# A change to a kernel

A Trainium2 kernel in Tile for eight cores. Each change is traced through the code before it is run; then its result is given, and at the end why.

## The reference

~~~python
import math
import jax, jax.numpy as jnp
from jax import lax
import numpy as np
D_MODEL = 1024
BATCH = 1
SEQ = 1024
DEPTH = 1
RET_WIDTH = D_MODEL
RET_HEADS = 8
RET_HEAD_DIM = RET_WIDTH // RET_HEADS
RET_CHUNK = 128
ROPE_BASE = 10000.0
LRU_WIDTH = D_MODEL
LRU_BLOCKS = 8
LRU_BLOCK_DIM = LRU_WIDTH // LRU_BLOCKS
LRU_C = 8.0
CONV_WIDTH = 4
MIX_WIDTH = RET_WIDTH + LRU_WIDTH
IN_SPLITS = (RET_WIDTH, 2 * RET_WIDTH, 3 * RET_WIDTH, 4 * RET_WIDTH, 4 * RET_WIDTH + LRU_WIDTH)
IN_WIDTH = 4 * RET_WIDTH + 2 * LRU_WIDTH
NORM_EPS = 1e-6
kernel_name = "hybrid_retention_rglru_parallel_heads"
def rms_norm(x, g):
    x32 = x.astype(jnp.float32)
    y = x32 * lax.rsqrt(jnp.mean(x32 * x32, axis=-1, keepdims=True) + NORM_EPS)
    return (y * g.astype(jnp.float32)).astype(x.dtype)
def rotary(x):
    T, d = x.shape[1], x.shape[-1]
    inv_freq = ROPE_BASE ** (-jnp.arange(0, d, 2, dtype=jnp.float32) / d)
    ang = jnp.arange(T, dtype=jnp.float32)[:, None] * inv_freq[None, :]
    cos = jnp.cos(ang)[None, :, None, :]
    sin = jnp.sin(ang)[None, :, None, :]
    x1, x2 = x[..., : d // 2], x[..., d // 2:]
    return jnp.concatenate([x1 * cos - x2 * sin, x1 * sin + x2 * cos], axis=-1)
def chunkwise_retention(q, k, v):
    B, T, H, d = q.shape
    C = RET_CHUNK
    nc = T // C
    log_g = jnp.log1p(-jnp.exp2(-5.0 - jnp.arange(H, dtype=jnp.float32)))
    idx = jnp.arange(C, dtype=jnp.float32)
    rel = idx[:, None] - idx[None, :]
    decay_mat = jnp.where(rel[None] >= 0,
                          jnp.exp(jnp.maximum(rel, 0.0)[None] * log_g[:, None, None]), 0.0)
    zeta = jnp.exp((C - 1 - idx)[None, :] * log_g[:, None])
    xi = jnp.exp((idx + 1)[None, :] * log_g[:, None])
    chunk_decay = jnp.exp(C * log_g)
    qc = q.reshape(B, nc, C, H, d)
    kc = k.reshape(B, nc, C, H, d)
    vc = v.reshape(B, nc, C, H, d)
    scores = jnp.einsum('bnqhd,bnkhd->bnhqk', qc, kc) * decay_mat[None, None]
    intra = jnp.einsum('bnhqk,bnkhe->bnqhe', scores, vc)
    kv = jnp.einsum('bnkhd,hk,bnkhe->nbhde', kc, zeta, vc)
    def step(state, kv_n):
        new_state = chunk_decay[None, :, None, None] * state + kv_n
        return new_state, state
    _, prev_states = lax.scan(step, jnp.zeros((B, H, d, d), jnp.float32), kv)
    prev_states = jnp.moveaxis(prev_states, 0, 1)
    cross = jnp.einsum('bnqhd,bnhde->bnqhe', qc, prev_states) * xi.T[None, None, :, :, None]
    return (intra + cross).reshape(B, T, H, d)
def group_norm_heads(o):
    mu = jnp.mean(o, axis=-1, keepdims=True)
    var = jnp.mean(jnp.square(o - mu), axis=-1, keepdims=True)
    return (o - mu) * lax.rsqrt(var + NORM_EPS)
def causal_depthwise_conv(x, w, b):
    T = x.shape[1]
    xp = jnp.pad(x, ((0, 0), (CONV_WIDTH - 1, 0), (0, 0)))
    out = b[None, None, :]
    for j in range(CONV_WIDTH):
        out = out + xp[:, j:j + T, :] * w[j][None, None, :]
    return out
def block_diag_linear(x, w, b):
    B, T, _ = x.shape
    xb = x.reshape(B, T, LRU_BLOCKS, LRU_BLOCK_DIM)
    y = jnp.einsum('btni,nio->btno', xb, w) + b[None, None]
    return y.reshape(B, T, LRU_WIDTH)
def rg_lru(x, gate_a_w, gate_a_b, gate_x_w, gate_x_b, lru_lambda):
    r = jax.nn.sigmoid(block_diag_linear(x, gate_a_w, gate_a_b))
    i = jax.nn.sigmoid(block_diag_linear(x, gate_x_w, gate_x_b))
    log_a = -LRU_C * r * jax.nn.softplus(-lru_lambda)[None, None, :]
    a = jnp.exp(log_a)
    mult = jnp.sqrt(jnp.maximum(1.0 - jnp.exp(2.0 * log_a), 0.0))
    b = mult * (i * x)
    def combine(left, right):
        a_l, b_l = left
        a_r, b_r = right
        return a_l * a_r, a_r * b_l + b_r
    _, h = lax.associative_scan(combine, (a, b), axis=1)
    return h
def setup_float32(seed: int = 0) -> dict:
    key = jax.random.key(0)
    ks = jax.random.split(key, 14)
    f32 = jnp.float32
    x = jax.random.normal(ks[0], (BATCH, SEQ, D_MODEL), f32)
    norm_in_g = 1.0 + 0.05 * jax.random.normal(ks[1], (D_MODEL,), f32)
    w_in = jax.random.normal(ks[2], (D_MODEL, IN_WIDTH), f32) * D_MODEL ** -0.5
    conv_w = jax.random.normal(ks[3], (CONV_WIDTH, LRU_WIDTH), f32) * CONV_WIDTH ** -0.5
    conv_b = 0.01 * jax.random.normal(ks[4], (LRU_WIDTH,), f32)
    gate_a_w = jax.random.normal(ks[5], (LRU_BLOCKS, LRU_BLOCK_DIM, LRU_BLOCK_DIM), f32) * LRU_BLOCK_DIM ** -0.5
    gate_a_b = 0.01 * jax.random.normal(ks[6], (LRU_BLOCKS, LRU_BLOCK_DIM), f32)
    gate_x_w = jax.random.normal(ks[7], (LRU_BLOCKS, LRU_BLOCK_DIM, LRU_BLOCK_DIM), f32) * LRU_BLOCK_DIM ** -0.5
    gate_x_b = 0.01 * jax.random.normal(ks[8], (LRU_BLOCKS, LRU_BLOCK_DIM), f32)
    a_c = jax.random.uniform(ks[9], (LRU_WIDTH,), f32, minval=0.9, maxval=0.999)
    a0 = a_c ** (1.0 / LRU_C)
    lru_lambda = jnp.log(a0) - jnp.log1p(-a0)
    w_out = jax.random.normal(ks[10], (MIX_WIDTH, D_MODEL), f32) * MIX_WIDTH ** -0.5
    norm_out_g = 1.0 + 0.05 * jax.random.normal(ks[11], (D_MODEL,), f32)
    return {"x": x, "norm_in_g": norm_in_g, "w_in": w_in, "conv_w": conv_w, "conv_b": conv_b,
            "gate_a_w": gate_a_w, "gate_a_b": gate_a_b, "gate_x_w": gate_x_w, "gate_x_b": gate_x_b,
            "lru_lambda": lru_lambda, "w_out": w_out, "norm_out_g": norm_out_g}
def reference_float32(x, norm_in_g, w_in, conv_w, conv_b, gate_a_w, gate_a_b, gate_x_w, gate_x_b,
              lru_lambda, w_out, norm_out_g):
    B, T, _ = x.shape
    f32 = jnp.float32
    h = x
    for _layer in range(DEPTH):
        xn = rms_norm(h, norm_in_g)
        proj = jnp.einsum('btd,de->bte', xn, w_in).astype(f32)
        q, k, v, g_ret, x_lru, g_lru = jnp.split(proj, IN_SPLITS, axis=-1)
        q = rotary(q.reshape(B, T, RET_HEADS, RET_HEAD_DIM))
        k = rotary(k.reshape(B, T, RET_HEADS, RET_HEAD_DIM)) * RET_HEAD_DIM ** -0.5
        v = v.reshape(B, T, RET_HEADS, RET_HEAD_DIM)
        o_ret = group_norm_heads(chunkwise_retention(q, k, v)).reshape(B, T, RET_WIDTH)
        y_ret = o_ret * jax.nn.silu(g_ret)
        xc = causal_depthwise_conv(x_lru, conv_w.astype(f32), conv_b.astype(f32))
        o_lru = rg_lru(xc, gate_a_w.astype(f32), gate_a_b.astype(f32), gate_x_w.astype(f32),
                       gate_x_b.astype(f32), lru_lambda.astype(f32))
        y_lru = o_lru * jax.nn.silu(g_lru)
        mixed = jnp.concatenate([y_ret, y_lru], axis=-1).astype(x.dtype)
        h = h + jnp.einsum('bte,ed->btd', mixed, w_out)
    return rms_norm(h, norm_out_g)
_drawn_inputs = setup_float32
def setup_float32(seed=0):
    import zlib
    import numpy as np
    out = dict(_drawn_inputs(seed))
    spreads = {}
    factors = {'conv_b': 2.954, 'gate_a_b': 64.0, 'gate_x_b': 64.0}
    for name, (base, spread) in spreads.items():
        noise = np.random.default_rng([zlib.crc32(name.encode()), seed]).standard_normal(out[name].shape)
        drawn = base * np.exp(spread * noise) if base else spread * noise
        out[name] = __import__('jax').numpy.asarray(drawn.astype(out[name].dtype))
    for name, factor in factors.items():
        out[name] = (out[name] * factor).astype(out[name].dtype)
    return out
def setup_inputs():
    return {k: jnp.asarray(v).astype(jnp.bfloat16) for k, v in setup_float32(0).items()}
def reference(**inputs):
    out = reference_float32(**{k: v.astype(jnp.float32) for k, v in inputs.items()})
    return jax.tree.map(lambda v: v.astype(jnp.bfloat16), out)
~~~

## The kernel

This version passes the check below. Parts that the changes do not touch are left out, as marked.

~~~python
import numpy as np
import ml_dtypes
import concourse.bass as bass
import concourse.tile as tile
from concourse import mybir
F32 = mybir.dt.float32
BF = mybir.dt.bfloat16
ALU = mybir.AluOpType
ACT = mybir.ActivationFunctionType
ALL = ("core_a", "core_b", "hbm")
T = 1024
D = 1024
C = 128
P = 256
PIECES = [(0, 256), (256, 256), (512, 256), (768, 128), (896, 128)]
NP = len(PIECES)
NT = P // C
NB = T // P
M0 = P // 8
EPS = 1e-6
STRIDE = 9.0
# ... lines 22 to 28 stand in the diff
class Op:
# ... lines 30 to 36 stand in the diff
            users[d].append(o)
    path = {}
    def down(o):
        if o.name not in path:
            path[o.name] = o.lead + o.dur + o.tail + LAT + max([down(u) for u in users[o.name]], default=0.0)
        return path[o.name]
    rank = {o.name: bias[o.p] - down(o) + RANK.get(o.name, 0.0) for o in ops}
    slot_time = {k: [0.0] * v for k, v in slots.items()}
    engine = {e: start for e in "PADGM"}
    wait = {o.name: len(o.deps) for o in ops}
    when = {o.name: o.lead for o in ops}
    ready = [o for o in ops if not o.deps]
    out, pe_ops = [], []
    while ready:
        best = None
        for o in ready:
            t = when[o.name]
            if o.alloc:
                free = slot_time[o.alloc.split(":")[0]]
# ... lines 56 to 62 left out
        _, o, t = best
        ready.remove(o)
        if o.alloc:
            free = slot_time[o.alloc.split(":")[0]]
# ... lines 67 to 81 left out
        if o.fn is not None:
            out.append((t, len(out), o.fn))
    if warm is not None:
        pe_ops.sort()
        for (t0, d), (t1, _) in zip(pe_ops, pe_ops[1:]):
            a, b = max(t0 + d, warm[1]()), t1 - 0.15
            if b - a > 0.3:
                out.append((a, len(out), lambda k=int((b - a) / 0.21): warm[0](k)))
    out.sort(key=lambda e: e[:2])
    return [e[2] for e in out]
def input_shard_spec():
    return {
        "conv_w": (None, ALL),
        "conv_b": (ALL,),
        "gate_a_w": (ALL, None, None),
        "gate_a_b": (ALL, None),
# ... lines 98 to 105 stand in the diff
    inv = 10000.0 ** (-np.arange(0, C, 2, dtype=np.float64) / C)
    ang = np.arange(T, dtype=np.float64)[None, :] * inv[:, None]
    cos = np.concatenate([np.cos(ang), np.cos(ang)], 0)
    sin = np.concatenate([np.sin(ang), -np.sin(ang)], 0)
# ... lines 110 to 112 left out
    i = np.arange(P)
    scale = C ** -0.5
    dec = np.zeros((8, C, NT * (NT + 1) // 2 * C + P))
# ... lines 116 to 132 left out
def kernel(tc, ins, outs):
# ... lines 134 to 139 left out
    NSC = dec_np.shape[2] - P
    with (
        tc.sbuf_pool(name="const", bufs=1) as cp,
        tc.sbuf_pool(name="work", bufs=2) as wp,
        tc.psum_pool(name="ps", bufs=1) as pp,
    ):
        x_sb = cp.tile([C, 2, D], BF, name="x_sb")
        xo = cp.tile([(NB - 1) * M0, D], BF, name="xo")
        wg = cp.tile([C, 8, 6, C], BF, name="wg")
# ... lines 149 to 164 stand in the diff
        gin = cp.tile([C, 8], BF, name="gin")
        nb = cp.tile([C, 2], F32, name="nb")
        sp = cp.tile([C, 2], F32, name="sp")
# ... lines 168 to 179 stand in the diff
        xv = x[0].rearrange("(t p) d -> p t d", p=C)
        wv = ins["w_in"].rearrange("(k p) (s c) -> p k s c", p=C, s=6)
        S = [dict() for _ in PIECES]
        G = {}
        def row(name):
# ... lines 185 to 197 stand in the diff
            nc.scalar.dma_start(out=x_sb[:, 0, :], in_=xv[:, 0, :])
            nc.scalar.dma_start(out=x_sb[:, 1, :], in_=xv[:, 1, :])
            nc.scalar.dma_start(out=prow[:], in_=ins["norm_in_g"].rearrange("(k p) -> k p", p=C))
            nc.scalar.preload_act_table_set("natural_log_exp_and_others")
            nc.sync.dma_start(
                out=xo[:],
                in_=x[0].rearrange("(q r i) d -> q r i d", q=NB, r=8)[1:, bass.ds(pid, 1), :, :])
            load_w(4)
            nc.sync.dma_start(out=prow2[0:4, :], in_=ins["conv_w"][:, :])
            load_w(0)
            nc.sync.dma_start(out=prow2[7:8, :], in_=row("lru_lambda"))
            load_w(1)
# ... lines 210 to 219 stand in the diff
                                    fill=0.0, base=0, channel_multiplier=1)
            nc.gpsimd.dma_start(out=prow2[4:5, :], in_=row("conv_b"))
            nc.gpsimd.dma_start(out=prow2[5:6, :], in_=ins["gate_a_b"][:, :])
            nc.gpsimd.dma_start(out=prow2[6:7, :], in_=ins["gate_x_b"][:, :])
            nc.vector.memset(wide[:], 0.0)
            nc.vector.memset(ones[:], 1.0 / C)
            nc.vector.memset(eps[:], EPS)
            nc.vector.memset(one[:], 1.0)
            nc.vector.memset(xl[:, 0:3], 0.0)
            pw = pp.tile([C, 512], F32, name="ph", bufs=1)
            def warm(k):
# ... lines 231 to 237 stand in the diff
            HD = D // 2
            def rstd(i, n=C, bias=eps):
                nc.scalar.activation(rs[i][:n], ss[i][:n], ACT.Ln, bias=bias[:n], scale=1.0 / D)
                nc.scalar.activation(rs[i][:n], rs[i][:n], ACT.Exp, scale=-0.5)
            def tr(i, n=C, tag="pj", bufs=3):
                pt = [pp.tile([C, 8, C], BF, name=tag, bufs=bufs), None]
                pt[1] = pt[0] if i == 2 else pp.tile([C, 8, C], BF, name="pgt", bufs=2)
                for k in range(8):
                    nc.tensor.transpose(pt[k // KD][:, k, :n], xs[i][:n, k * C:(k + 1) * C], ident[:n, :n])
                return pt
            def evac(i, pt):
                nc.vector.tensor_tensor(xn0[0][:, :, i * C:(i + 1) * C], pt[0][:, 0:KD, :],
                                        gin[:, 0:KD].unsqueeze(2).broadcast_to([C, KD, C]), op=ALU.mult)
# ... lines 251 to 273 stand in the diff
        def proj(p, s, dst):
            t0, n = PIECES[p]
            b, o = t0 // P, t0 % P
            for k in range(8):
# ... lines 278 to 285 stand in the diff
        def piece(cc, p):
            t0, n = PIECES[p]
            nt = n // C
            tsl = slice(t0, t0 + n)
            H = C // 2
            Q = S[p]
            def ps(name, shape, bufs):
                return pp.tile(shape, F32, name=name, bufs=bufs)
            def sb(name, shape, dt=F32):
                Q[name] = wp.tile(shape, dt, name=name)
                return Q[name]
            def xl_proj():
                Q["px"] = ps("pj", [C, n], 3)
                if p == 0:
                    for t in range(nt):
# ... lines 301 to 306 left out
            def xl_evac():
                nc.scalar.activation(xl[:, 3 + t0:3 + t0 + n], Q["px"][:], ACT.Copy)
            def qk_proj():
                Q["pq"] = ps("pj", [C, 2, n], 3)
                proj(p, 0, Q["pq"][:, 0, :])
            def k_proj():
                proj(p, 1, Q["pq"][:, 1, :])
            def qk_evac():
                nc.scalar.activation(sb("qk", [C, 2, n], BF)[:], Q["pq"][:], ACT.Copy)
            def conv():
                cv = sb("cv", [C, n])
                nc.vector.tensor_scalar(cv[:], xl[:, t0:t0 + n], pf[:, 8:9], pf[:, 12:13], op0=ALU.mult, op1=ALU.add)
                sb("xc", [C, n], BF)
                for j in range(1, 4):
                    dst = cv if j < 3 else Q["xc"]
# ... lines 322 to 331 stand in the diff
                    nc.tensor.matmul(Q["pg"][:, i, :], lhsT=gw[:, i, :], rhs=Q["xc"][:], start=True, stop=True)
            def eg_exp():
                sb("eg", [C, 2, n])
                for i in range(2):
                    nc.scalar.activation(Q["eg"][:, i, :], Q["pg"][:, i, :], ACT.Exp, bias=nb[:, i:i + 1], scale=-1.0)
            def rope_a():
                rb, qk = sb("rb", [C, 2, n], BF), Q["qk"]
                nc.vector.tensor_tensor(rb[:H], qk[H:], rope[H:, 1:2, tsl].broadcast_to([H, 2, n]), op=ALU.mult)
                nc.vector.tensor_tensor(rb[H:], qk[:H], rope[:H, 1:2, tsl].broadcast_to([H, 2, n]), op=ALU.mult)
            def rope_b():
                eng = nc.gpsimd if POOL_ROPE[p] else nc.vector
                eng.tensor_tensor(sb("ra", [C, 2, n], BF)[:], Q["qk"][:], rope[:, 0:1, tsl].broadcast_to([C, 2, n]), op=ALU.mult)
            def rope_c():
                nc.vector.tensor_tensor(Q["ra"][:], Q["ra"][:], Q["rb"][:], op=ALU.add)
            def qx():
                if p > 0:
                    nc.gpsimd.tensor_tensor(sb("qx", [C, n], BF)[:], Q["ra"][:, 0, :], dec[:, NSC:NSC + n], op=ALU.mult)
            def eg_clamp():
                clamp(Q["eg"][:])
# ... lines 351 to 363 stand in the diff
                for j in range(nt):
                    w = n - j * C
                    nc.tensor.matmul(Q["psc"][:, off:off + w], lhsT=Q["ra"][:, 1, j * C:(j + 1) * C],
                                     rhs=Q["ra"][:, 0, j * C:n], start=True, stop=True)
                    off += w
                Q["off"] = off
            def kT():
                if p < NP - 1:
                    Q["pk"] = pp.tile([C, 8, C], BF, name="ps", bufs=1)
                    for j in range(nt):
                        nc.tensor.transpose(Q["pk"][:, j, :], Q["ra"][:, 1, j * C:(j + 1) * C], ident[:])
            def decay():
                nc.vector.tensor_tensor(sb("sc", [C, Q["off"]], BF)[:], Q["psc"][:], dec[:, 0:Q["off"]], op=ALU.mult)
            def kz():
                if p < NP - 1:
# ... lines 379 to 384 left out
            def o_mm():
                Q["po"] = ps("po", [C, 2, n], 1)
                po = Q["po"]
                if p > 0:
                    nc.tensor.matmul(po[:, 0, :], lhsT=S[p - 1]["sb"][:], rhs=Q["qx"][:], start=True, stop=False)
# ... lines 390 to 411 left out
                    nc.vector.tensor_copy(sb("sb", [C, C], BF)[:], state[:])
# ... lines 413 to 431 left out
            def scan():
# ... lines 433 to 435 left out
                nc.vector.tensor_tensor_scan(sb("h", [C, n])[:], Q["a"][:], Q["m"][:], init, op0=ALU.mult, op1=ALU.add)
            def o_sq():
                nc.scalar.activation(sb("o2", [C, n], BF)[:], Q["po"][:, 0, :], ACT.Square)
            def var_mm():
                nc.tensor.matmul(Q["po"][:, 1, :], lhsT=ones[:], rhs=Q["o2"][:], start=True, stop=True)
            def var_ln():
                nc.scalar.activation(sb("lv", [C, n])[:], Q["po"][:, 1, :], ACT.Ln, bias=eps[:])
            def tg_exp():
                nc.scalar.activation(sb("tg", [C, 2, n])[:], Q["pgt"][:], ACT.Exp, scale=-1.0)
            def tg_clamp():
                clamp(Q["tg"][:])
            def tg_ln():
                nc.scalar.activation(Q["tg"][:], Q["tg"][:], ACT.Ln)
            def gl_exp():
                nc.scalar.activation(Q["tg"][:, 1, :], Q["tg"][:, 1, :], ACT.Exp, scale=-1.0)
# ... lines 451 to 458 stand in the diff
                nc.scalar.activation(Q["lv"][:], Q["lv"][:], ACT.Exp, scale=-1.0)
# ... lines 460 to 465 stand in the diff
            def act(w, bias=0):
                return 0.09 + w / 1200 + 0.094 * bias
            def dve(w, rate=1.0):
                return 0.08 + w / (960 * rate)
            def mm(cols):
                return 0.000512 * cols
            pj = 8 * mm(n)
            xr = "xn%d" % (t0 // P)
            offw = nt * (nt + 1) // 2 * C
            last = p == NP - 1
            prev = p - 1
            L = []
            def op(fn, eng, dur, deps, alloc=None, free=(), extra=()):
                L.append(Op(f"{fn.__name__}.{p}", eng, dur, [f"{d}.{p}" for d in deps] + list(extra), fn, p,
                            alloc, free))
# ... lines 481 to 486 left out
            op(gates, "P", 2 * mm(n), ["conv"], "pj:pg")
            op(eg_exp, "A", 2 * act(n, 1), ["gates"], free=["pj:pg"])
            op(eg_clamp, "D", dve(2 * n, 2), ["eg_exp"])
            op(eg_ln, "A", act(2 * n), ["eg_clamp"])
            op(r_exp, "A", act(n), ["eg_ln"])
            op(a_exp, "A", act(n, 1), ["r_exp"], extra=["par2"])
            op(m_sq, "G", 0.1 + n / 440, ["a_exp"])
            op(m_one, "D", dve(n, 2), ["m_sq"])
            op(m_ln, "A", act(n), ["m_one"])
            op(m_mix, "D", dve(n), ["m_ln"])
            op(m_exp2, "A", act(n), ["m_mix"])
            op(u_mul, "G", 0.1 + n / 440, ["m_exp2"])
            op(scan, "D", dve(2 * n), ["u_mul", "a_exp"], extra=[f"scan.{prev}"] if p else [])
            op(rope_a, "D", 2 * dve(2 * n, 2), ["qk_evac"], extra=["rope0"])
# ... lines 501 to 510 stand in the diff
            op(gl_proj, "P", pj, ["gr_proj"], extra=[xr, "w5"])
            op(tg_exp, "A", act(2 * n), ["gl_proj"])
            op(tg_clamp, "D", dve(2 * n, 2), ["tg_exp"])
            op(tg_ln, "A", act(2 * n), ["tg_clamp"])
            op(gl_exp, "A", act(n), ["tg_ln"])
            op(gl_mul, "D", dve(n), ["gl_exp"])
            op(y_lru, "G", 0.1 + n / 440, ["gl_mul", "scan"])
            op(o_mm, "P", mm(offw + n), ["v_evac", "decay", "qx"], "po:po", extra=[f"st_cast.{prev}"] if p else [])
            if not last:
                op(kT, "P", mm(n), ["rope_c"], "ps:pk")
                op(kz, "D", nt * 0.19, ["kT"], free=["ps:pk"])
                op(kv_mm, "P", mm(n), ["kz", "v_evac"], "ps:pkv")
                op(kv_upd, "D", 0.26, ["kv_mm"], free=["ps:pkv"], extra=[f"st_cast.{prev}"] if p else [])
                op(st_cast, "D", 0.14, ["kv_upd"])
            op(o_sq, "A", act(n), ["o_mm"])
            op(var_mm, "P", mm(n), ["o_sq"])
            op(var_ln, "A", act(n, 1), ["var_mm"])
            op(e_mix, "D", dve(n), ["var_ln", "tg_ln"])
# ... lines 529 to 543 stand in the diff
                    Q["left"] = [len(YW[p])] * nt
                first = Q["left"][t] == len(YW[p])
# ... lines 546 to 569 stand in the diff
                nc.scalar.activation(Q["st"][:], Q["st"][:], ACT.Ln, bias=eps[:], scale=1.0 / D)
# ... lines 571 to 593 stand in the diff
                Op(f"fsum.{p}", "D", 0.09, [f"hx.{p}"], fsum, p),
                Op(f"frs.{p}", "A", 0.45, [f"fsum.{p}"], frs, p),
                Op(f"fmul.{p}", "D", 0.4 * nt, [f"frs.{p}"], fmul, p),
                Op(f"outx.{p}", "M", 1.56 * f, [f"fmul.{p}"], None, p, lead=1.0, tail=1.0),
            ]
            return L
        def setup(cc, H):
            def own_a():
                nc.scalar.activation(H["xs"][2][:H["no"]], xo[:], ACT.Square, accum_out=H["ss"][2][:H["no"]])
                H["rstd"](2, H["no"])
            def own_b():
                nc.vector.tensor_scalar(H["xs"][2][:H["no"]], xo[:], H["rs"][2][:H["no"]], None, op0=ALU.mult)
            def own_c():
                G["pt2"] = H["tr"](2, H["no"])[0]
            def own_d():
                for b in range(1, NB):
                    nc.vector.tensor_tensor(xns[b][:], G["pt2"][:, :, (b - 1) * M0:b * M0],
                                            gin[:].unsqueeze(2).broadcast_to([C, 8, M0]), op=ALU.mult)
            def own_e():
                exchange(cc, xnb[1], xns[1], cc.sems[1])
                nc.gpsimd.dma_start(out=rope[:, :, P:T], in_=rope_d[:, :, P:T])
# ... lines 615 to 629 stand in the diff
                nc.scalar.activation(sp[:, 0:1], pf[:, 15:16], ACT.Abs)
                nc.scalar.activation(sp[:, 0:1], sp[:, 0:1], ACT.Exp, scale=-1.0)
                nc.scalar.activation(sp[:, 0:1], sp[:, 0:1], ACT.Ln, bias=one[:])
            def par_d():
                nc.vector.tensor_tensor(csp[:], sp[:, 0:1], sp[:, 1:2], op=ALU.add)
                nc.vector.tensor_scalar(csp[:], csp[:], -8.0, None, op0=ALU.mult)
# ... lines 636 to 642 stand in the diff
                Op("own_c", "P", 0.45, ["own_b"], own_c, 0, "pj:pt2"),
                Op("own_d", "D", 1.02, ["own_c"], own_d, 0, None, ["pj:pt2"]),
                Op("own_e", "G", 3.0, ["own_d"], own_e, 0),
                ev("dma0", 13.4),
# ... lines 647 to 653 stand in the diff
                Op("wo", "-", 0.0, ["wox"], None, 0),
                Op("par_a", "P", 0.05, ["p2"], par_a, 0, "ps:pp2"),
                Op("par_b", "D", 0.45, ["par_a"], par_b, 0, None, ["ps:pp2"]),
                Op("par", "-", 0.0, ["par_b"], None, 0),
                Op("par_c", "A", 0.7, ["par_b"], par_c, 0),
                Op("par_d", "D", 0.5, ["par_c"], par_d, 0),
                Op("par2", "-", 0.0, ["par_d"], None, 0),
            ]
        with tc.collective(replica_groups=[list(range(8))], sems=NB + 2 * NP + 1,
                           shared_outs=[t[:] for t in xnb[1:] + sum(yall, []) + hall]) as cc, tc.manual_schedule():
            H = head()
            ops = setup(cc, H)
            for p in range(NP):
                ops += piece(cc, p) + outp(cc, p)
# ... lines 668 to 670 left out
            bias = {}
# ... lines 672 to 675 left out
            tail = {}
            def warm(k):
                if "pw" not in tail:
                    tail["pw"] = pp.tile([C, 2, P], F32, name="pgt", bufs=2)
                for _ in range(k):
                    nc.tensor.matmul(tail["pw"][:, 0, :], lhsT=ones[:], rhs=wide[:, 0:P], start=True, stop=True)
            times = {}
            for fn in schedule(ops, bias, {"pj": 3, "ps": 1, "po": 1, "pgt": 2, "ph": 1},
                               warm=(warm, lambda: times[f"y_ret2.{NP - 2}"] + 0.5), times=times):
                fn()
~~~

## The check

Each version is built for the chip and then run in the instruction-level simulator with its race detector on. The run must end, and the outputs must be finite and agree with the reference within bounds. A version can fail by a data race, a semaphore race, a deadlock, NaN or inf, wrong values, a read of memory that it has not written, or a refusal by the build. The simulator fills memory that was never written with NaN and refuses most reads of bytes that still belong to an earlier tile. Tile gives a tile its slot at its first write; tiles of one tag take their slots in the order in which the code first writes them, while other ready work may be reordered; a deadlock over slots is found when the kernel is built.

## Change 1, to the kernel above

~~~diff
--- before.py
+++ after.py
@@ -22,7 +22,9 @@
 POOL_ROPE = [True, True, True, False, False]
 RANK = {}
 EARLY = [False] * NP
+SPLIT = [n == P for _, n in PIECES]
 YW = [(2,)] * (NP - 1) + [(1, 1)]
+START = 6.9
 LAT = 0.13
 ALPHA = 0.0
 KD = 5
@@ -30,7 +32,7 @@
     def __init__(self, name, eng, dur, deps, fn, p, alloc=None, free=(), lead=0.0, tail=0.0):
         self.name, self.eng, self.dur, self.deps, self.fn, self.p = name, eng, dur, deps, fn, p
         self.alloc, self.free, self.lead, self.tail = alloc, list(free), lead, tail
-def schedule(ops, bias, slots, start=7.5, warm=None, times=None):
+def schedule(ops, bias, slots, start=START, warm=None, times=None):
     users = {o.name: [] for o in ops}
     for o in ops:
         for d in o.deps:
@@ -98,8 +100,8 @@
         "gate_x_w": (ALL, None, None),
         "gate_x_b": (ALL, None),
         "lru_lambda": (ALL,),
-        "w_out": (None, ALL),
-        "norm_out_g": (ALL,),
+        "w_out": (None, ("core_b", "hbm")),
+        "norm_out_g": (("core_b", "hbm"),),
     }
 def _tables():
     half = C // 2
@@ -149,16 +151,20 @@
         rope = cp.tile([C, 2, T], BF, name="rope")
         dec = cp.tile([C, NSC + P], BF, name="dec")
         vec = cp.tile([C, NT + 2], F32, name="vec")
-        wo = cp.tile([C, 16, C], BF, name="wo")
+        wo = cp.tile([C, 16, 2 * C], BF, name="wo")
+        wo2 = cp.tile([C, 16, C], BF, name="wo2")
         gw = cp.tile([C, 2, C], BF, name="gw")
-        xres = cp.tile([C, 8, C], BF, name="xres")
-        gout = cp.tile([C, C], BF, name="gout")
+        xres = cp.tile([C, sum(SPLIT), 2 * C], BF, name="xres")
+        xres2 = cp.tile([C, NP - sum(SPLIT), C], BF, name="xres2")
+        gout = cp.tile([C, 2 * C], BF, name="gout")
+        gout2 = cp.tile([C, C], BF, name="gout2")
+        wvc = cp.tile([C, 8, C], BF, name="wvc")
+        wvm = cp.tile([C, 8], F32, name="wvm")
         prow = cp.tile([8, C], BF, name="prow")
         prow2 = cp.tile([8, C], BF, name="prow2")
         ident = cp.tile([C, C], BF, name="ident")
         ones = cp.tile([C, C], BF, name="ones")
         wide = cp.tile([C, 512], BF, name="wide")
-        cmat = cp.tile([C, C], BF, name="cmat")
         eps = cp.tile([C, 1], F32, name="eps")
         one = cp.tile([C, 1], F32, name="one")
         pf = cp.tile([C, 16], F32, name="pf")
@@ -168,12 +174,13 @@
         csp = cp.tile([C, 1], F32, name="csp")
         state = cp.tile([C, C], F32, name="state")
         xl = cp.tile([C, 3 + T], BF, name="xl")
-        ysend = [[cp.tile([C, w * n], BF, name=f"ysend{p}_{i}") for i, w in enumerate(YW[p])]
-                 for p, (_, n) in enumerate(PIECES)]
-        yall = [[cp.tile([C, 8, w * n], BF, name=f"yall{p}_{i}") for i, w in enumerate(YW[p])]
+        ysend = [[cp.tile([C, 8, 2, n // 2] if SPLIT[p] else [C, w * n], BF, name=f"ysend{p}_{i}")
+                  for i, w in enumerate(YW[p])] for p, (_, n) in enumerate(PIECES)]
+        yall = [[cp.tile([C, 8, n if SPLIT[p] else w * n], BF, name=f"yall{p}_{i}") for i, w in enumerate(YW[p])]
                 for p, (_, n) in enumerate(PIECES)]
-        hsend = [cp.tile([C, n // 2 + n // C], F32, name=f"hsend{p}") for p, (_, n) in enumerate(PIECES)]
-        hall = [cp.tile([C, 8, n // 2 + n // C], F32, name=f"hall{p}") for p, (_, n) in enumerate(PIECES)]
+        HS = [1 if SPLIT[p] else n // C for p, (_, n) in enumerate(PIECES)]
+        hsend = [cp.tile([C, n // 2 + HS[p]], F32, name=f"hsend{p}") for p, (_, n) in enumerate(PIECES)]
+        hall = [cp.tile([C, 8, n // 2 + HS[p]], F32, name=f"hall{p}") for p, (_, n) in enumerate(PIECES)]
         xn0 = [cp.tile([C, w, P], BF, name=f"xn0{i}") for i, w in enumerate((KD, 8 - KD))]
         xns = [None] + [cp.tile([C, 8, M0], BF, name=f"xns{b}") for b in range(1, NB)]
         xnb = [None] + [cp.tile([C, 8, 8, M0], BF, name=f"xnb{b}") for b in range(1, NB)]
@@ -185,13 +192,20 @@
             return ins[name].rearrange("(o c) -> o c", o=1)
         pid = nc.sync.partition_id()
         pid_g = nc.gpsimd.partition_id()
+        pid_v = nc.vector.partition_id()
         def load_w(s):
             nc.sync.dma_start(out=wg[:, :, s, :], in_=wv[:, :, s, bass.ds(pid * C, C)])
         def exchange(cc, dst, src, sem):
             d, f = dst[:], src[:]
+            if len(f.shape) == 4:
+                inc = cc.remote_dma_broadcast_einops(d, f.rearrange("p s i f -> p s (i f)"), remote_sem=sem,
+                                                     rearrange="R p S f -> S p R f")
+                cc.wait_inc(sem, inc, acquire=[dst[:]])
+                return
             if len(f.shape) == 3:
-                d = d.rearrange("p r k i -> p r (k i)")
-                f = f.rearrange("p k i -> p (k i)")
+                inc = cc.remote_dma_broadcast_einops(d, f, remote_sem=sem, repeat="R p k i -> S p k R i")
+                cc.wait_inc(sem, inc, acquire=[dst[:]])
+                return
             inc = cc.remote_dma_broadcast_einops(d, f, remote_sem=sem, repeat="R p f -> S p R f")
             cc.wait_inc(sem, inc, acquire=[dst[:]])
         def head():
@@ -210,10 +224,10 @@
             nc.sync.dma_start(out=gw[:, 0, :], in_=ins["gate_a_w"][0])
             nc.sync.dma_start(out=gw[:, 1, :], in_=ins["gate_x_w"][0])
             nc.sync.dma_start(out=rope[:, :, 0:P], in_=rope_d[:, :, 0:P])
-            load_w(2)
+            load_w(3)
             nc.sync.dma_start(out=dec[:], in_=dec_d[bass.ds(pid, 1), :, :].rearrange("o p f -> p (o f)"))
             nc.sync.dma_start(out=vec[:], in_=vec_d[bass.ds(pid, 1), :, :].rearrange("o p f -> p (o f)"))
-            load_w(3)
+            load_w(2)
             load_w(5)
             nc.gpsimd.memset(ident[:], 1.0)
             nc.gpsimd.affine_select(ident[:], ident[:], pattern=[[-1, C]], compare_op=ALU.is_equal,
@@ -231,7 +245,7 @@
                 for _ in range(k):
                     nc.tensor.matmul(pw[:], lhsT=ones[:], rhs=wide[:], start=True, stop=True)
             warm(9)
-            ss = [cp.tile([C, 1], F32, name=f"ss{i}") for i in range(4)]
+            ss = [cp.tile([C, 1], F32, name=f"ss{i}") for i in range(6)]
             rs = [cp.tile([C, 1], F32, name=f"rs{i}") for i in range(3)]
             xs = [cp.tile([C, D], BF, name=f"xs{i}") for i in range(3)]
             no = (NB - 1) * M0
@@ -251,23 +265,25 @@
                 for k in range(KD, 8):
                     nc.scalar.activation(xn0[1][:, k - KD, i * C:(i + 1) * C], pt[1][:, k, :], ACT.Copy,
                                          scale=pf[:, k:k + 1])
-            nc.scalar.activation(xs[0][:], x_sb[:, 0, :], ACT.Square, accum_out=ss[0][:])
-            rstd(0)
+            def sumsq(i, src, j, n=C):
+                nc.vector.scalar_tensor_tensor(xs[i][:n, HD:], src[:, HD:], 1.0, src[:, HD:],
+                                               op0=ALU.mult, op1=ALU.mult, accum_out=ss[j][:n])
+                nc.vector.tensor_scalar(ss[j][:n], ss[j][:n], 1.0 / D, EPS, op0=ALU.mult, op1=ALU.add)
+                nc.scalar.activation(xs[i][:n, :HD], src[:, :HD], ACT.Square, accum_out=ss[i][:n])
+            sumsq(0, x_sb[:, 0, :], 4)
+            rstd(0, bias=ss[4])
             ppar = pp.tile([C, 8], BF, name="ps", bufs=1)
             nc.tensor.transpose(ppar[:], prow[:], ident[:8, :8])
-            nc.vector.scalar_tensor_tensor(xs[1][:, HD:], x_sb[:, 1, HD:], 1.0, x_sb[:, 1, HD:],
-                                           op0=ALU.mult, op1=ALU.mult, accum_out=ss[3][:])
-            nc.vector.tensor_scalar(ss[3][:], ss[3][:], 1.0 / D, EPS, op0=ALU.mult, op1=ALU.add)
-            nc.scalar.activation(xs[1][:, :HD], x_sb[:, 1, :HD], ACT.Square, accum_out=ss[1][:])
+            sumsq(1, x_sb[:, 1, :], 3)
             nc.vector.tensor_scalar(xs[0][:], x_sb[:, 0, :], rs[0][:], None, op0=ALU.mult)
             nc.vector.tensor_copy(pf[:, 0:8], ppar[:])
             nc.vector.tensor_copy(gin[:], pf[:, 0:8])
             rstd(1, bias=ss[3])
             pt0 = tr(0)
-            warm(2)
+            warm(1)
             nc.vector.tensor_scalar(xs[1][:], x_sb[:, 1, :], rs[1][:], None, op0=ALU.mult)
             pt1 = tr(1)
-            warm(3)
+            warm(1)
             evac(0, pt0)
             evac(1, pt1)
             return dict(rstd=rstd, tr=tr, xs=xs, ss=ss, rs=rs, no=no)
@@ -278,8 +294,7 @@
                 if b == 0:
                     rhs, d = xn0[k // KD][:, k % KD, o:o + n], dst
                 else:
-                    rhs = xnb[b][:, o // M0:(o + n) // M0, k, :]
-                    d = dst.rearrange("c (r i) -> c r i", i=M0)
+                    rhs, d = xnb[b][:, k, :, :].rearrange("c r i -> c (r i)")[:, o:o + n], dst
                 nc.tensor.matmul(d, lhsT=wg[:, k, s, :], rhs=rhs, start=(k == 0), stop=(k == 7))
         def clamp(e):
             nc.vector.tensor_scalar(e, e, 2.0 ** 60, 1.0, op0=ALU.min, op1=ALU.add)
@@ -322,10 +337,15 @@
                     nc.vector.scalar_tensor_tensor(dst[:], xl[:, t0 + j:t0 + j + n], pf[:, 8 + j:9 + j], cv[:],
                                                    op0=ALU.mult, op1=ALU.add)
             def v_proj():
-                Q["pv"] = ps("pj", [C, 2, n], 3)
-                proj(p, 2, Q["pv"][:, 0, :])
-            def vf_evac():
-                nc.scalar.activation(sb("vf", [C, n], BF)[:], Q["pv"][:, 0, :], ACT.Copy)
+                Q["pv"] = ps("pj", [C, nt, C], 3)
+                b, o = t0 // P, t0 % P
+                for t in range(nt):
+                    for k in range(8):
+                        if b == 0:
+                            lhsT = xn0[k // KD][:, k % KD, o + t * C:o + (t + 1) * C]
+                        else:
+                            lhsT = xnb[b][:, k, :, :].rearrange("c r i -> c (r i)")[:, o + t * C:o + (t + 1) * C]
+                        nc.tensor.matmul(Q["pv"][:, t, :], lhsT=lhsT, rhs=wvc[:, k, :], start=(k == 0), stop=(k == 7))
             def gates():
                 Q["pg"] = ps("pj", [C, 2, n], 3)
                 for i in range(2):
@@ -351,13 +371,8 @@
             def gr_proj():
                 Q["pgt"] = ps("pgt", [C, 2, n], 2)
                 proj(p, 3, Q["pgt"][:, 0, :])
-            def v_center():
-                for t in range(nt):
-                    nc.tensor.matmul(Q["pv"][:, 1, t * C:(t + 1) * C], lhsT=Q["vf"][:, t * C:(t + 1) * C],
-                                     rhs=cmat[:], start=True, stop=True)
             def v_evac():
-                sb("v", [C, nt, C], BF)
-                nc.vector.tensor_copy(Q["v"][:].rearrange("c t e -> c (t e)"), Q["pv"][:, 1, :])
+                nc.scalar.activation(sb("v", [C, nt, C], BF)[:], Q["pv"][:], ACT.Copy)
             def scores():
                 Q["psc"] = ps("ps", [C, nt * (nt + 1) // 2 * C], 1)
                 off = 0
@@ -451,8 +466,21 @@
             def gl_mul():
                 nc.vector.tensor_tensor(Q["tg"][:, 1, :], Q["pgt"][:, 1, :], Q["tg"][:, 1, :], op=ALU.mult)
             def y_lru():
+                if SPLIT[p]:
+                    nc.gpsimd.tensor_tensor(ysend[p][0][:, 0:5:4, 1, :], half(Q["h"][:]), half(Q["tg"][:, 1, :]),
+                                            op=ALU.mult)
+                    return
                 dst = ysend[p][-1]
                 nc.gpsimd.tensor_tensor(dst[:, dst.shape[1] - n:], Q["h"][:], Q["tg"][:, 1, :], op=ALU.mult)
+            def half(ap):
+                return ap.rearrange("c (g i) -> c g i", g=2)
+            def dup(i):
+                v = ysend[p][0][:].rearrange("c (g s) i f -> c g s i f", g=2)
+                nc.vector.tensor_copy(v[:, :, 1:4, i, :], v[:, :, 0:1, i, :].broadcast_to([C, 2, 3, n // 2]))
+            def dup_l():
+                dup(1)
+            def dup_r():
+                dup(0)
             def e_mix():
                 nc.vector.scalar_tensor_tensor(Q["lv"][:], Q["lv"][:], 0.5, Q["tg"][:, 0, :], op0=ALU.mult, op1=ALU.add)
             def e_exp():
@@ -460,6 +488,10 @@
             def y_ret():
                 nc.vector.tensor_tensor(Q["lv"][:], Q["pgt"][:, 0, :], Q["lv"][:], op=ALU.mult)
             def y_ret2():
+                if SPLIT[p]:
+                    nc.vector.tensor_tensor(ysend[p][0][:, 0:5:4, 0, :], half(Q["po"][:, 0, :]), half(Q["lv"][:]),
+                                            op=ALU.mult)
+                    return
                 nc.vector.tensor_tensor(ysend[p][0][:, 0:n], Q["po"][:, 0, :], Q["lv"][:], op=ALU.mult)
             def send(i):
                 exchange(cc, yall[p][i], ysend[p][i], cc.sems[NB + 2 * NP if i else NB + p])
@@ -501,10 +533,8 @@
             op(rope_b, *(("G", 0.1 + n / 220) if POOL_ROPE[p] else ("D", dve(2 * n, 2))), ["qk_evac"])
             op(rope_c, "D", 0.1 + dve(2 * n, 2), ["rope_a", "rope_b"])
             op(qx, "G", 0.1 + n / 480 if p else 0.0, ["rope_c"])
-            op(v_proj, "P", pj, [], "pj:pv", extra=[xr, "w2"])
-            op(vf_evac, "A", act(n), ["v_proj"])
-            op(v_center, "P", mm(n), ["vf_evac"], extra=["par"])
-            op(v_evac, "D", dve(n), ["v_center"], free=["pj:pv"])
+            op(v_proj, "P", pj, [], "pj:pv", extra=[xr, "wvc"])
+            op(v_evac, "A", act(n), ["v_proj"], free=["pj:pv"])
             op(scores, "P", mm(offw), ["rope_c"], "ps:psc")
             op(decay, "D", dve(offw), ["scores"], free=["ps:psc"])
             op(gr_proj, "P", pj, [], "pgt:pgt", extra=[xr, "w3"])
@@ -529,15 +559,27 @@
             op(e_exp, "A", act(n), ["e_mix"])
             op(y_ret, "D", dve(n), ["e_exp"])
             op(y_ret2, "D", dve(n), ["y_ret"], free=["po:po", "pgt:pgt"], extra=[f"gl_mul.{p}"])
+            if SPLIT[p]:
+                op(dup_l, "D", 0.33, ["y_lru"])
+                op(dup_r, "D", 0.33, ["y_ret2"])
             for i, w in enumerate(YW[p]):
-                src = [["y_ret2", "y_lru"]] if len(YW[p]) == 1 else [["y_ret2"], ["y_lru"]]
+                src = [["dup_r", "dup_l"] if SPLIT[p] else ["y_ret2", "y_lru"]] if len(YW[p]) == 1 else [["y_ret2"], ["y_lru"]]
                 L.append(Op(f"send{i}.{p}", "G", 0.1, [f"{k}.{p}" for k in src[i]], lambda i=i: send(i), p))
-                L.append(Op(f"yx{i}.{p}", "M", 1.46 * w * n / P, [f"send{i}.{p}"], None, p, lead=0.5, tail=0.35))
+                L.append(Op(f"yx{i}.{p}", "M", 1.46 * (1 if SPLIT[p] else w) * n / P, [f"send{i}.{p}"], None, p, lead=0.5, tail=0.35))
             return L
         def outp(cc, p):
             t0, n = PIECES[p]
             nt = n // C
             Q = S[p]
+            npc = sum(SPLIT[:p]) if SPLIT[p] else p - sum(SPLIT[:p])
+            def mm2(j):
+                if "ph" not in Q:
+                    Q["ph"] = pp.tile([C, 2 * C], F32, name="ph", bufs=1)
+                    nc.tensor.matmul(Q["ph"][:], lhsT=ident[:], rhs=xres[:, npc, :], start=True, stop=False)
+                for k in range(4 * j, 4 * j + 4):
+                    for i in range(2):
+                        nc.tensor.matmul(Q["ph"][:], lhsT=yall[p][0][:, k, i * C:(i + 1) * C], rhs=wo[:, 8 * i + k, :],
+                                         start=False, stop=(k == 7 and i == 1))
             def mm(t, i):
                 if "ph" not in Q:
                     Q["ph"] = pp.tile([C, nt, C], F32, name="ph", bufs=1)
@@ -546,24 +588,35 @@
                 Q["left"][t] -= 1
                 dst = Q["ph"][:, t, :]
                 if first:
-                    nc.tensor.matmul(dst, lhsT=ident[:], rhs=xres[:, t0 // C + t, :], start=True, stop=False)
+                    nc.tensor.matmul(dst, lhsT=ident[:], rhs=xres2[:, npc, :], start=True, stop=False)
                 w = YW[p][i]
                 for k in range(8 * w):
                     o = (k // 8) * n + t * C
-                    nc.tensor.matmul(dst, lhsT=yall[p][i][:, k % 8, o:o + C], rhs=wo[:, 8 * i + k, :],
+                    nc.tensor.matmul(dst, lhsT=yall[p][i][:, k % 8, o:o + C], rhs=wo2[:, 8 * i + k, :],
                                      start=False, stop=(Q["left"][t] == 0 and k == 8 * w - 1))
             def hsq():
+                if SPLIT[p]:
+                    jk = wp.tile([C, 2 * C], F32, name="jk2")
+                    nc.scalar.activation(jk[:], Q["ph"][:], ACT.Square, accum_out=hsend[p][:, n // 2:n // 2 + 1])
+                    return
                 for t in range(nt):
                     jk = wp.tile([C, C], F32, name="jk")
                     nc.scalar.activation(jk[:], Q["ph"][:, t, :], ACT.Square,
                                          accum_out=hsend[p][:, n // 2 + t:n // 2 + t + 1])
             def hg():
+                if SPLIT[p]:
+                    nc.vector.tensor_tensor(hsend[p][:, 0:n // 2].bitcast(BF), Q["ph"][:], gout[:], op=ALU.mult)
+                    return
                 hb16 = hsend[p][:, 0:n // 2].bitcast(BF).rearrange("p (t c) -> p t c", t=nt)
-                nc.vector.tensor_tensor(hb16, Q["ph"][:], gout[:].unsqueeze(1).broadcast_to([C, nt, C]), op=ALU.mult)
+                nc.vector.tensor_tensor(hb16, Q["ph"][:], gout2[:].unsqueeze(1).broadcast_to([C, nt, C]), op=ALU.mult)
             def hsend_x():
                 exchange(cc, hall[p], hsend[p], cc.sems[NB + NP + p])
             def fsum():
                 Q["st"] = wp.tile([C, nt], F32, name="st")
+                if SPLIT[p]:
+                    nc.vector.tensor_reduce(Q["st"][:], hall[p][:, :, n // 2:].rearrange("p (g c) t -> p g (c t)", g=2),
+                                            axis=mybir.AxisListType.X, op=ALU.add)
+                    return
                 nc.vector.tensor_reduce(Q["st"][:], hall[p][:, :, n // 2:].rearrange("p r t -> p t r"),
                                         axis=mybir.AxisListType.X, op=ALU.add)
             def frs():
@@ -571,23 +624,31 @@
                 nc.scalar.activation(Q["st"][:], Q["st"][:], ACT.Exp, scale=-0.5)
             def fmul():
                 ot = wp.tile([C, nt, D], BF, name="ot")
-                for t in range(nt):
+                for g in range(2 if SPLIT[p] else 0):
+                    nc.vector.tensor_scalar(ot[:, g, :].rearrange("p (r c) -> p r c", r=4),
+                                            hall[p][:, 4 * g:4 * g + 4, 0:n // 2].bitcast(BF),
+                                            Q["st"][:, g:g + 1], None, op0=ALU.mult)
+                for t in range(0 if SPLIT[p] else nt):
                     nc.vector.tensor_scalar(
-                        ot[:, t, :].rearrange("p (r c) -> p r c", r=8),
-                        hall[p][:, :, t * C // 2:(t + 1) * C // 2].bitcast(BF),
+                        ot[:, t, :].rearrange("p (c g e) -> p c g e", c=4, g=2),
+                        hall[p][:, :, t * C // 2:(t + 1) * C // 2].bitcast(BF).rearrange("p (g c) e -> p c g e", g=2),
                         Q["st"][:, t:t + 1], None, op0=ALU.mult)
                 nc.sync.dma_start(out=out[0, t0:t0 + n, :].rearrange("(t p) c -> p t c", p=C), in_=ot[:])
             f = n / P
             L = []
             done = []
-            for t in range(nt):
+            for j in range(2 if SPLIT[p] else 0):
+                L.append(Op(f"om0{j}.{p}", "P", 1.07, ["om00." + str(p)] if j else [f"yx0.{p}", "wo"],
+                            lambda j=j: mm2(j), p, None if j else "ph:ph"))
+                done = [f"om0{j}.{p}"]
+            for t in range(0 if SPLIT[p] else nt):
                 for i, w in enumerate(YW[p]):
                     al = "ph:ph" if t == 0 and i == 0 else None
-                    dep = [f"yx{i}.{p}", "wo"] + ([f"om00.{p}"] if not al else [])
+                    dep = [f"yx{i}.{p}", "wo2"] + ([f"om00.{p}"] if not al else [])
                     L.append(Op(f"om{t}{i}.{p}", "P", 0.56 * w, dep, lambda t=t, i=i: mm(t, i), p, al))
                     done.append(f"om{t}{i}.{p}")
             L += [
-                Op(f"hsq.{p}", "A", 0.3 * nt, done, hsq, p),
+                Op(f"hsq.{p}", "A", 0.4 if SPLIT[p] else 0.3 * nt, done, hsq, p),
                 Op(f"hg.{p}", "D", 0.08 + n / 960, [f"hsq.{p}"] if EARLY[p] else done, hg, p, None, ["ph:ph"]),
                 Op(f"hsx.{p}", "G", 0.1, [f"hsq.{p}", f"hg.{p}"], hsend_x, p),
                 Op(f"hx.{p}", "M", 1.48 * f, [f"hsx.{p}"], None, p, lead=0.5, tail=0.3),
@@ -615,15 +676,28 @@
                 exchange(cc, xnb[2], xns[2], cc.sems[2])
                 nc.gpsimd.dma_start(out=wo[:], in_=ins["w_out"].rearrange("(k p) c -> p k c", p=C))
                 exchange(cc, xnb[3], xns[3], cc.sems[3])
-                nc.gpsimd.dma_start(out=xres[:], in_=xv[:, :, bass.ds(pid_g * C, C)])
-                nc.gpsimd.dma_start(out=gout[:], in_=row("norm_out_g").broadcast_to([C, C]))
+                nc.gpsimd.dma_start(out=gout[:], in_=row("norm_out_g").broadcast_to([C, 2 * C]))
+                c, g = pid_g % 4, pid_g // 4
+                xq = x[0].rearrange("(q p) d -> p q d", p=C)
+                for i in range(sum(SPLIT)):
+                    nc.gpsimd.dma_start(out=xres[:, i, :],
+                                        in_=xq[:, bass.ds(g + 2 * i, 1), bass.ds(c * (2 * C), 2 * C)])
+                nc.gpsimd.dma_start(out=xres2[:], in_=xq[:, 2 * sum(SPLIT):, bass.ds(c * (2 * C) + g * C, C)])
+            def wo_half():
+                nc.vector.tensor_copy(wo2[:], wo[:, :, bass.ds((pid_v // 4) * C, C)])
+            def gout_half():
+                nc.vector.tensor_copy(gout2[:], gout[:, bass.ds((pid_v // 4) * C, C)])
+            def wv_mean():
+                nc.vector.tensor_reduce(wvm[:], wg[:, :, 2, :], axis=mybir.AxisListType.X, op=ALU.add)
+            def wv_sub():
+                nc.vector.scalar_tensor_tensor(wvc[:], wvm[:].unsqueeze(2).broadcast_to([C, 8, C]), -1.0 / C,
+                                               wg[:, :, 2, :], op0=ALU.mult, op1=ALU.add)
             def par_a():
                 ppar2 = pp.tile([C, 8], BF, name="ps", bufs=1)
                 nc.tensor.transpose(ppar2[:], prow2[:], ident[:8, :8])
                 G["pp2"] = ppar2
             def par_b():
                 nc.vector.tensor_copy(pf[:, 8:16], G["pp2"][:])
-                nc.vector.tensor_scalar(cmat[:], ident[:], 1.0 / C, None, op0=ALU.subtract)
                 nc.vector.tensor_scalar(nb[:], pf[:, 13:15], -1.0, None, op0=ALU.mult)
                 nc.vector.tensor_scalar(sp[:, 1:2], pf[:, 15:16], -1.0, 0.0, op0=ALU.mult, op1=ALU.max)
             def par_c():
@@ -636,7 +710,7 @@
             def ev(name, t):
                 return Op(name, "-", 0.0, [], None, 0, lead=t)
             return [
-                ev("xn0", 7.45), ev("h2", 7.75), ev("w4", 6.0), ev("w0", 7.5), ev("w1", 8.9), ev("w2", 11.1), ev("w3", 13.1),
+                ev("xn0", 6.95), ev("h2", 7.35), ev("w4", 6.0), ev("w0", 7.5), ev("w1", 8.9), ev("w3", 11.1), ev("w2", 13.1),
                 ev("w5", 14.5), ev("rope0", 9.6), ev("p2", 7.7),
                 Op("own_a", "A", 1.45, ["h2"], own_a, 0),
                 Op("own_b", "D", 0.4, ["own_a"], own_b, 0),
@@ -647,7 +721,13 @@
                 Op("xn1x", "M", 1.46, ["own_d", "dma0"], None, 0, lead=0.5, tail=0.35),
                 Op("xn2x", "M", 2.62, ["xn1x"], None, 0, tail=0.35),
                 Op("xn3x", "M", 4.4, ["xn2x"], None, 0, tail=0.35),
-                Op("wox", "M", 1.64, ["xn3x"], None, 0, tail=1.0),
+                Op("wox", "M", 4.4, ["xn3x"], None, 0, tail=1.0),
+                Op("wo_half", "D", 0.65, ["wox"], wo_half, 2),
+                Op("gout_half", "D", 0.12, ["wo_half"], gout_half, 2),
+                Op("wo2", "-", 0.0, ["gout_half"], None, 2),
+                Op("wv_mean", "D", 1.15, ["w2"], wv_mean, 0),
+                Op("wv_sub", "D", 1.15, ["wv_mean"], wv_sub, 0),
+                Op("wvc", "-", 0.0, ["wv_sub"], None, 0),
                 Op("xn1", "-", 0.0, ["xn1x"], None, 0),
                 Op("xn2", "-", 0.0, ["xn2x"], None, 0),
                 Op("xn3", "-", 0.0, ["xn3x"], None, 0),
~~~

### Trace

1. Hunks in diff order.
 - Constants: `SPLIT` is [T,T,T,F,F], and `START` is 6.9.
 - Sharding: `w_out` columns and `norm_out_g` go over ("core_b","hbm"), so four shards of 256.
 - Tiles: `wo` widens, and `wo2`, `xres2`, `gout2`, `wvc`, `wvm` are new. `cmat` is gone. `ysend`, `yall`, `hsend` and `hall` are reshaped.
 - `exchange`: a 4-D all-to-all branch, and a 3-D branch with layout k R i.
 - Head: the order of weight loads, six `ss`, `sumsq`, fewer warm matmuls.
 - `proj` and `v_proj`: new `xnb` indexing; v is formed with centred weights; `vf_evac` and `v_center` are removed.
 - y: split `y_lru` and `y_ret2`, plus `dup_l` and `dup_r`.
 - `outp`: `mm2` in tag "ph"; split `hsq`, `hg`, `fsum`, `fmul`.
 - Setup: `xres`, `xres2`, `gout` loads, `wo_half`, `gout_half`, `wv_mean`, `wv_sub`, and their ops.

2. Start-up statistics. `sumsq(0, x_sb[:, 0, :], 4)` sums squares of columns 512..1023 into `ss[4]` on Vector, then forms `ss[4]/D + EPS`. Scalar sums columns 0..511 into `ss[0]`. `rstd(0, bias=ss[4])` takes Ln(ss0/D + ss4), which is the mean square plus EPS once. The second call uses `ss[1]` and `ss[3]`; `own_a` keeps `ss[2]` with the default `eps`. Does a junk write land on live data? The two engines write disjoint halves of `xs[i]`, and the later scaling of `xs[i]` follows by tile dependency. It closes.

3. The gathered xn. `xnb[b]` is [C,8,8,32], and its middle axes now mean k then R. The source is [C,8,32], and `repeat="R p k i -> S p k R i"` puts rank R at [:, k, R, :]. The read is `xnb[b][:, k, :, :].rearrange("c r i -> c (r i)")[:, o:o + n]`. For piece 1, b=1 and o=0, so it takes 256 contiguous tokens. For piece 4, b=3 and o=128, so ranks 4..7. `xo` gives rank r tokens r*32..r*32+31 of each block, which agrees.

4. v. For t=0 and t=1 the loop runs all eight k before the next t, so the groups in the bank of `pv` are closed in turn. The Trainium skill says a first matmul clears written bits of the whole bank, not data. Group t=0 is finished by then and keeps its values. lhsT is [C,128] tokens and rhs is `wvc[:, k, :]`, giving [token, e], the layout that `v_center` gave.
 `wvm` sums each weight row over e, and `wv_sub` forms w - sum/128. The projection is linear in its weights, so the centring equals the old I - 1/C product. b=0 uses `xn0[k // KD][:, k % KD, ...]`: k=5 gives tile 1 index 0, and k=7 index 2 of three. It closes.

5. Who writes `wvc` before the read? `wv_mean` depends on "w2", whose load is emitted in `head()`. `v_proj` depends on "wvc", which follows `wv_sub`. The evacuation is now on Scalar from PSUM to SBUF, with `free=["pj:pv"]` still on `v_evac`. No printed line still names `vf_evac`, `v_center` or `cmat`. "par" still exists as an op.

6. Split send. `ysend[p][0]` is [C,8,2,128]. `[:, 0:5:4, 1, :]` picks slots 0 and 4, so shape [C,2,128], matching `half(Q["h"][:])` of 256 tokens. `dup` views slots as g=2, s=4 and copies s=0 to s=1..3: slot 0 fills 1..3 and slot 4 fills 5..7. `dup(1)` covers lru and `dup(0)` ret. Is any byte sent unwritten? 8 slots × 2 halves are all covered, and the send waits `["dup_r", "dup_l"]`. The `y_lru` inputs `h` and `tg` are SBUF, so GpSimd touches no PSUM.

7. Exchange. The source becomes [C,8,256], and "R p S f -> S p R f" gives receiver S the slot S of each R in `yall[p][0]` [C,8,256]. Receivers 0..3 hold the first 128 tokens and 4..7 the second. The columns are 0..127 ret and 128..255 lru. Each semaphore index, `NB + p` and `NB + NP + p`, is still used once, and the increment comes from the call. The builder's `rearrange` keyword is not shown in the code; nothing printed contradicts it.

8. `mm2`. j=0 writes residual, then k=0..3 with i=0,1; j=1 does k=4..7 with stop at k=7, i=1. lhsT is `yall[p][0][:, k, i * C:(i + 1) * C]`, and rhs is `wo[:, 8 * i + k, :]` [C,256]. Row block 8i+k is correct for the concatenation ret then lru. The output [C,256] F32 is 1 KiB, within one bank. "om01" depends on "om00", so `start` is first.

9. Residual. With c = pid%4 and g = pid//4, `xres[:, i, :]` takes row block g+2i, columns c*256..c*256+255: piece 1 is blocks 2 and 3, as required. `npc` is 0,1,2 for split pieces and 0,1 for pieces 3 and 4. `xres2` takes blocks 6 and 7 at column c*256+g*128. Does the DMA refuse [C,1,256] against [C,256]? The load of `xo` already moves a four-axis view into a two-axis tile, so that form is accepted. Sharding over the two inner axes matches pid%4 when core_a is the outer digit; the mesh order is not printed, but ALL names core_a first.

10. Half weights. `wo_half` copies `wo[:, :, bass.ds((pid_v // 4) * C, C)]`, offset 0 or 128 of 256, in bounds. It steps along the free dimension only, from Vector's own register. `gout_half` is alike. Both precede "wo2", on which the `mm` ops depend; `hg` for pieces 3 and 4 follows those. "wo_half" waits "wox" after "xn3x", placed from at least 13.4 µs on, while `own_e` with the `wo` load starts after `own_d`. Could the read be emitted before the load? The modelled chain adds over 12 µs after 13.4, so no sign of that.

11. Norm and output. Split `hsend` is 128+1 words, where 128 words hold 256 bf16 values. `hsq` puts one sum at word 128. `fsum` groups eight ranks as (g c), giving [C,2]: each sum covers four column shards of one token half. `fmul` for g=1 reads ranks 4..7 into `ot[:, 1, :]` as r=4, c=256, and scales by `st[:, 1:2]`. For piece 3 the output view "p (c g e)" meets rank g*4+c, column c*256+g*128. That is the same column that `wo2` used.

12. Slots and space. "pj" 3, "ps" 1, "po" 1, "pgt" 2, "ph" 1 make eight banks, unchanged. Does the shared "ph" stall? The next `om00` waits on `hg`, and the `hsq` reader runs on Scalar with no need of the newer tile. Lines 56 to 62 and 67 to 81 of the scheduler are left out, so the exact interleaving of "pj" is not proved; frees still follow each allocation. SBUF: `wo` and `wo2` add 8 KiB, `ysend` 9 KiB, `yall` saves 12 KiB, and the rest is a few KiB. Growth near 10 KiB is small.

13. Operand legality. `y_ret2` and `hg` have one PSUM input each. `dup` has partition plus three dims. `wv_sub` mixes F32 and bf16 SBUF inputs that both start at partition 0, so no quadrants differ. `wvm` accumulates in F32.

14. Weighing. No fault was found. The riskiest new access is the read of all eight slots of `ysend` by the all-to-all; `v[:, :, 1:4, i, :]` in `dup`, with the send's dependency on both dups, closes it. Residual doubt lies in the unseen slot scheduling, in register-offset reads, and in the mesh order. The forecast is a pass.

Verdict before the run: it passes the check (chance of passing: 77 in 100).

### Result

The version passed the check.

## Why change 1 passed

A near version gave wrong values:

~~~text
AssertionError: relative error 6.129117e-01 > 2e-2
assert 0.6129116892607468 < 0.02
~~~

From that version to this one:

~~~diff
--- before.py
+++ after.py
@@ -631,6 +631,6 @@
                 for t in range(0 if SPLIT[p] else nt):
                     nc.vector.tensor_scalar(
-                        ot[:, t, :].rearrange("p (r c) -> p r c", r=8),
-                        hall[p][:, :, t * C // 2:(t + 1) * C // 2].bitcast(BF),
+                        ot[:, t, :].rearrange("p (c g e) -> p c g e", c=4, g=2),
+                        hall[p][:, :, t * C // 2:(t + 1) * C // 2].bitcast(BF).rearrange("p (g c) e -> p c g e", g=2),
                         Q["st"][:, t:t + 1], None, op0=ALU.mult)
                 nc.sync.dma_start(out=out[0, t0:t0 + n, :].rearrange("(t p) c -> p t c", p=C), in_=ot[:])
~~~

It passes because column ownership agrees at both ends for the two unsplit pieces. Sharding `w_out` over `("core_b", "hbm")` gives a core the 256 columns at c*256, and `wo_half` cuts the 128 at `(pid_v // 4) * C`. So rank r = 4g + c computes columns from c*256 + g*128. The residual slice for `xres2`, `c * (2 * C) + g * C`, names the same columns.

The place that could most easily break is the gather in `fmul`, since `hall` is indexed by rank. The pair `"p (c g e) -> p c g e"` for `ot` and `"p (g c) e -> p c g e"` for `hall` sends rank 4g + c to block 2c + g.

The near version kept `"p (r c) -> p r c"`, which sends rank r to block r. The right blocks for ranks 0 to 7 are 0, 2, 4, 6, 1, 3, 5, 7, so six of eight land wrongly. This happens only in the last two pieces, 256 of 1024 tokens, so 3/16 of the outputs are wrong. If the misplaced values are unrelated to the true ones, the relative error is sqrt(2 · 3/16) ≈ 0.612; the message gives 0.6129. The sum in `fsum` covers all eight ranks, so the order does not alter it. The rule comes from the code.

The trace in hindsight. Step 11 decided it: "meets rank g*4+c, column c*256+g*128" and "the same column that `wo2` used" is exactly what the near version broke. Step 14 ranked the `ysend` read as riskiest, but step 11 had closed the real place.

One number is off: step 12's "Growth near 10 KiB" recounts to about 8: `wo` and `wo2` +8, `ysend` +9, `yall` −12, about +3 for the rest.

Steps 7, 9, 10 and 12 rested partly on unprinted matter: the `rearrange` keyword, the mesh order, whether the `wo` load is emitted first, and the scheduler's left-out lines. The pass settles them for this version in the simulator; a chip was not run.

To carry over. When a change alters which output columns each core owns, follow the rank-to-column map through weight slice, residual slice and the final gather, including the pieces that keep the old path.
